# A change to a kernel

A Trainium2 kernel in Tile for eight cores. Each change is traced through the code before it is run; then its result is given, and at the end why.

## The inputs

From the reference program:

~~~python
D_MODEL = 1024
BATCH = 1
SEQ = 256
DEPTH = 1
CHUNK = 64
HEAD_DIM = 64
FOX_HEADS = 8
HGRN_HEADS = 8
FOX_WIDTH = FOX_HEADS * HEAD_DIM
HGRN_WIDTH = HGRN_HEADS * HEAD_DIM
N_BRANCHES = 2
Q_BLOCK = 128
N_EXPERTS = 16
N_GROUPS = 4
EXPERTS_PER_GROUP = N_EXPERTS // N_GROUPS
TOP_K = 2
D_EXPERT = D_MODEL
MOE_BLOCK = 512
LN_EPS = 1e-5
RMS_EPS = 1e-6
MASK_VALUE = -1e30
ALPHA = (2 * DEPTH) ** 0.25
BETA = (8 * DEPTH) ** -0.25
IN_SIZES = (FOX_WIDTH, FOX_WIDTH, FOX_WIDTH, FOX_HEADS, HGRN_WIDTH, HGRN_WIDTH, HGRN_WIDTH, HGRN_WIDTH, N_BRANCHES * D_MODEL)
N_IN = sum(IN_SIZES)
VALUE_SLOTS = (2, 6)
FOX_F_SLOT = 3
kernel_name = 'hybrid_fox_hgrn2_grouped_moe_deepnorm'
_drawn_inputs = setup_float32
def setup_float32(seed: int = 0) -> dict:
    key = jax.random.key(0)
    ks = jax.random.split(key, 24)
    nrm = jax.random.normal
    f32 = jnp.float32
    col_scale = jnp.concatenate([jnp.full((s,), BETA if i in VALUE_SLOTS else 1.0, f32) for i, s in enumerate(IN_SIZES)])
    fox_f_off = sum(IN_SIZES[:FOX_F_SLOT])
    b_in = 0.02 * nrm(ks[4], (DEPTH, N_IN), f32)
    b_in = b_in.at[:, fox_f_off:fox_f_off + FOX_HEADS].add(jnp.linspace(1.0, 4.0, FOX_HEADS))
    return {
        'x': nrm(ks[0], (BATCH, SEQ, D_MODEL), f32),
        'ln_in_g': 1.0 + 0.02 * nrm(ks[1], (D_MODEL,), f32),
        'ln_in_b': 0.02 * nrm(ks[2], (D_MODEL,), f32),
        'w_in': nrm(ks[3], (DEPTH, D_MODEL, N_IN), f32) * D_MODEL ** -0.5 * col_scale,
        'b_in': b_in,
        'w_fox_branch': nrm(ks[5], (DEPTH, FOX_WIDTH, D_MODEL), f32) * FOX_WIDTH ** -0.5 * BETA,
        'hgrn_lb_logits': 0.1 * nrm(ks[6], (DEPTH, HGRN_WIDTH), f32),
        'hgrn_norm_g': 1.0 + 0.02 * nrm(ks[7], (DEPTH, HGRN_WIDTH), f32),
        'w_hgrn_branch': nrm(ks[8], (DEPTH, HGRN_WIDTH, D_MODEL), f32) * HGRN_WIDTH ** -0.5 * BETA,
        'w_mix_out': nrm(ks[9], (DEPTH, D_MODEL, D_MODEL), f32) * D_MODEL ** -0.5 * BETA,
        'b_mix_out': 0.02 * nrm(ks[10], (DEPTH, D_MODEL), f32),
        'ln1_g': 1.0 + 0.02 * nrm(ks[11], (DEPTH, D_MODEL), f32),
        'ln1_b': 0.02 * nrm(ks[12], (DEPTH, D_MODEL), f32),
        'router_w': nrm(ks[13], (D_MODEL, N_EXPERTS), f32) * D_MODEL ** -0.5,
        'router_b': 0.01 * nrm(ks[14], (N_EXPERTS,), f32),
        'expert_w1': nrm(ks[15], (DEPTH, N_EXPERTS, D_MODEL, D_EXPERT), f32) * D_MODEL ** -0.5,
        'expert_w3': nrm(ks[16], (DEPTH, N_EXPERTS, D_MODEL, D_EXPERT), f32) * D_MODEL ** -0.5 * BETA,
        'expert_w2': nrm(ks[17], (DEPTH, N_EXPERTS, D_EXPERT, D_MODEL), f32) * D_EXPERT ** -0.5 * BETA,
        'ln2_g': 1.0 + 0.02 * nrm(ks[18], (DEPTH, D_MODEL), f32),
        'ln2_b': 0.02 * nrm(ks[19], (DEPTH, D_MODEL), f32),
    }
def setup_float32(seed=0):
    import zlib
    import numpy as np
    out = dict(_drawn_inputs(seed))
    spreads = {}
    factors = {'hgrn_norm_g': 22.971,
     'ln2_g': 24.3,
     'ln2_b': 23.848,
     'b_mix_out': 2.724,
     'router_b': 2.692}
    for name, (base, spread) in spreads.items():
        noise = np.random.default_rng([zlib.crc32(name.encode()), seed]).standard_normal(out[name].shape)
        drawn = base * np.exp(spread * noise) if base else spread * noise
        out[name] = __import__('jax').numpy.asarray(drawn.astype(out[name].dtype))
    for name, factor in factors.items():
        out[name] = (out[name] * factor).astype(out[name].dtype)
    return out
def setup_inputs():
    return {k: jnp.asarray(v).astype(jnp.bfloat16) for k, v in setup_float32(0).items()}
~~~

## The kernel

This version passes the check below.

~~~python
import ml_dtypes
import numpy as np
import concourse.bass as bass
from concourse import mybir
F32 = mybir.dt.float32
BF = mybir.dt.bfloat16
AF = mybir.ActivationFunctionType
OP = mybir.AluOpType
AX = mybir.AxisListType
GROUPS = [list(range(8))]
ALPHA = 2.0 ** 0.25
LN_EPS = 1e-5
RMS_EPS = 1e-6
CAP = 64
KORD = (0, 5, 1, 6, 2, 7, 3, 4)
WARM = 44
G1, G2, G3, G4 = 9, 16, 23, 25
PIECES = ((0, 512), (512, 768), (768, 1024))
ET = mybir.EngineType
LNEXP = "natural_log_exp_and_others"
ALL8 = ("core_a", "core_b", "hbm")
def input_shard_spec():
    return {
        "w_fox_branch": (None, None, ALL8),
        "w_hgrn_branch": (None, None, ALL8),
        "hgrn_norm_g": (None, ALL8),
        "w_mix_out": (None, ALL8, None),
        "expert_w1": (None, ALL8, None, None),
        "expert_w3": (None, ALL8, None, None),
        "expert_w2": (None, ALL8, None, None),
    }
def _consts():
    i = np.arange(128)
    r, c = i[:, None], i[None, :]
    cols = {}
    cols["U"] = (r <= c)
    levels = []
    masks = []
    for j in range(7):
        m = 64 >> j
        ref = (i // (2 * m)) * 2 * m + m - 1
        right = i > ref
        M = np.zeros((128, 128))
        for t in range(128):
            if right[t]:
                M[ref[t] + 1 : t + 1, t] = 1
            else:
                M[t + 1 : ref[t] + 1, t] = 1
        levels.append(M)
        tr = i[right]
        masks.append(((r // (2 * m)) == (tr[None, :] // (2 * m))) & (~right[:, None]))
    seq = [
        ("U", r <= c),
        ("L4", levels[4]), ("L5", levels[5]), ("L6", levels[6]),
        ("M70", r > c),
        ("L0", levels[0]), ("L1", levels[1]), ("L2", levels[2]), ("L3", levels[3]),
        ("LM", np.concatenate(masks, 1)),
        ("SU", r < c),
        ("MASK", np.where(c > r, -1e30, 0.0)),
        ("B64", ((r // 64) == (c // 64)) / 64.0),
        ("TOK", ((r % 32) == (c % 32)) / 1024.0),
        ("SEL", np.concatenate([((r % 16) == (np.arange(32)[None, :] - 16 * t)) for t in range(2)], 1)),
    ]
    off, arrs, o = {}, [], 0
    for n, a in seq:
        off[n] = o
        arrs.append(np.asarray(a, dtype=np.float64))
        o += a.shape[1]
    C = np.concatenate(arrs, 1).astype(ml_dtypes.bfloat16)
    ident = np.concatenate([np.eye(128), (np.arange(128)[:, None] == np.arange(128)[None, :] // 32)], 1).astype(ml_dtypes.bfloat16)
    own = np.zeros((8, 128, 2, 32))
    for s in range(8):
        for t in range(2):
            for p in range(16):
                tok = 32 * s + 16 * t + p
                own[s, tok % 128, tok // 128, 16 * t + p] = 1
    return off, C, ident, own.reshape(8, 128, 64).astype(ml_dtypes.bfloat16)
def kernel(tc, ins, outs):
    nc = tc.nc
    out = outs[0]
    PS = bass.MemoryType.PSUM
    off, Cn, identn, ownn = _consts()
    c_dram = nc.inline_tensor(Cn, name="kconst")
    i_dram = nc.inline_tensor(identn, name="kident")
    o_dram = nc.inline_tensor(ownn, name="kown")
    NC = Cn.shape[1]
    V, S, T, G = nc.vector, nc.scalar, nc.tensor, nc.gpsimd
    with (
        tc.tile_pool(name="sb", bufs=1) as sb,
        tc.tile_pool(name="ps", bufs=8, space=PS) as psp,
        tc.manual_schedule(engines={ET.PE, ET.Activation, ET.DVE, ET.SP}),
    ):
        def bank(name, dt=F32):
            return psp.tile([128, 512 if dt == F32 else 1024], dt, name=name, tag="b")
        S.preload_act_table_set(LNEXP)
        x = ins["x"]
        xs = sb.tile([128, 2, 1024], BF, name="xs")
        nc.sync.dma_start(out=xs[:, 0, :], in_=x[0, 0:128, :])
        nc.scalar.dma_start(out=xs[:, 1, :], in_=x[0, 128:256, :])
        ident = sb.tile([128, 256], BF, name="ident")
        nc.scalar.dma_start(out=ident[:], in_=i_dram[:, :])
        lnrow = sb.tile([16, 128], BF, name="lnrow")
        G.dma_start(out=lnrow[0:8, :], in_=ins["ln_in_g"].rearrange("(a b) -> a b", b=128))
        G.dma_start(out=lnrow[8:16, :], in_=ins["ln_in_b"].rearrange("(a b) -> a b", b=128))
        spid = nc.sync.partition_id()
        gpid = nc.gpsimd.partition_id()
        w_in = ins["w_in"]
        W = sb.tile([128, 8, 706], BF, name="W")
        bro = sb.tile([1, 706], BF, name="bro")
        b_in = ins["b_in"]
        V.memset(W[:, :, 193:194], 0.0)
        V.memset(bro[:, 449:450], 0.0)
        SEGS = ((2056, 2, 512, 64, 194), (1536, 1, 0, 1, 192), (1024, 1, 0, 64, 128), (1544, 2, 1536, 64, 322), (0, 2, 512, 64, 0), (3592, 2, 1024, 128, 450))
        def wload(base, nseg, step, n, dst):
            wv = w_in[0].rearrange("(k p) n -> p k n", p=128)
            for s in range(nseg):
                nc.sync.dma_start(
                    out=W[:, :, dst + s * n : dst + (s + 1) * n],
                    in_=wv[:, :, bass.ds(spid * n + (base + s * step), n)],
                )
        def bload(base, nseg, step, n, dst):
            src = b_in[:, bass.ds(gpid * n + base, (nseg - 1) * step + n)]
            if nseg > 1:
                src = bass.AP(src.tensor, src.offset, [src.ap[0], [step, nseg], [1, n]])
                G.dma_start(out=bro[:, dst : dst + nseg * n].rearrange("p (s n) -> p s n", s=nseg), in_=src)
            else:
                G.dma_start(out=bro[:, dst : dst + n], in_=src)
        for a in SEGS[:5]:
            wload(*a)
        for a in ((1544, 4, 512, 64, 192), (0, 3, 512, 64, 0), (1536, 1, 0, 1, 448), (3592, 2, 1024, 128, 450)):
            bload(*a)
        ngrow = sb.tile([1, 64], BF, name="ngrow")
        G.dma_start(out=ngrow[:], in_=ins["hgrn_norm_g"][:, :])
        vrow = sb.tile([4, 7, 256], BF, name="vrow")
        VN = ("ln_in_g", "ln_in_b", "b_mix_out", "ln1_g", "ln1_b", "ln2_g", "ln2_b")
        for i_, n in enumerate(VN):
            v = ins[n]
            v = (v if len(v.shape) == 1 else v[0]).rearrange("(q c) -> q c", q=4)
            G.dma_start(out=vrow[:, i_, :], in_=v)
        cst = sb.tile([128, NC], BF, name="cst")
        nc.sync.dma_start(out=cst[:], in_=c_dram[:, :])
        wload(*SEGS[5])
        own = sb.tile([128, 64], BF, name="own")
        nc.sync.dma_start(out=own[:], in_=o_dram[bass.ds(spid, 1), :, :].rearrange("o p f -> (o p) f"))
        WB = sb.tile([128, 8, 128], BF, name="WB")
        nc.sync.dma_start(out=WB[0:64], in_=ins["w_fox_branch"][0].rearrange("(r c) n -> c r n", c=64))
        nc.sync.dma_start(out=WB[64:128], in_=ins["w_hgrn_branch"][0].rearrange("(r c) n -> c r n", c=64))
        WM = sb.tile([128, 1024], BF, name="WM")
        nc.sync.dma_start(out=WM[:], in_=ins["w_mix_out"][0])
        RW = sb.tile([128, 8, 16], BF, name="RW")
        nc.sync.dma_start(out=RW[:], in_=ins["router_w"].rearrange("(k p) e -> p k e", p=128))
        rbrow = sb.tile([1, 16], BF, name="rbrow")
        nc.sync.dma_start(out=rbrow[:], in_=ins["router_b"].rearrange("(o e) -> o e", o=1))
        EW = {}
        chunks = []
        for nm in ("expert_w1", "expert_w3", "expert_w2"):
            for e in range(2):
                EW[nm, e] = sb.tile([128, 8, 1024], BF, name=f"{nm}_{e}")
        def wchunk(nm, e, k0, k1, c0, c1):
            src = ins[nm][0, e].rearrange("(k p) n -> p k n", p=128)
            ch = nc.sync.dma_start(out=EW[nm, e][:, k0:k1, c0:c1], in_=src[:, k0:k1, c0:c1])
            chunks.append(ch)
        plan = []
        for nm, e in (("expert_w1", 0), ("expert_w3", 0), ("expert_w1", 1), ("expert_w3", 1)):
            for k in range(8):
                plan.append((nm, e, k, k + 1, 0, 1024))
        for (c0, c1), ks in zip(PIECES, (((0, 4), (4, 8)), ((0, 8),), ((0, 4), (4, 8)))):
            for k, kn in ks:
                for e in range(2):
                    plan.append(("expert_w2", e, k, kn, c0, c1))
        def load_chunks(upto, *insts):
            first = len(chunks)
            for a in plan[first:upto]:
                wchunk(*a)
            for inst in insts if upto > first else ():
                tc.add_manual_dep(chunks[first].ins, inst.ins.name, mybir.DependencyInfo(mybir.DependencyClass.Sync, mybir.DependencyReason.DATA), reason="pace")
        load_chunks(G1)
        def cc(name, n=128):
            return cst[:, off[name] : off[name] + n]
        ones = sb.tile([128, 128], BF, name="ones")
        V.memset(ones[:], 1.0)
        eps_ln = sb.tile([128, 1], F32, name="eps_ln")
        V.memset(eps_ln[:], LN_EPS)
        eps_rms = sb.tile([128, 1], F32, name="eps_rms")
        V.memset(eps_rms[:], RMS_EPS)
        one_c = sb.tile([128, 1], F32, name="one_c")
        V.memset(one_c[:], 1.0)
        ones256 = sb.tile([1, 256], BF, name="ones256")
        V.memset(ones256[:], 1.0)
        vpid = nc.vector.partition_id()
        iot = sb.tile([128, CAP], F32, name="iot")
        G.iota(iot[:], [[1, CAP]], base=256, channel_multiplier=0, allow_small_or_imprecise_dtypes=True)
        def warm(n, ref=None):
            wp = bank("wp")
            for _ in range(n):
                T.matmul(wp[:, 0:128], ones[:], ones[:], start=True, stop=True)
        lnp = bank("lnp", BF)
        lngb = sb.tile([128, 16], F32, name="lngb")
        xh = sb.tile([128, 2, 1024], BF, name="xh")
        warm(66)
        T.transpose(lnp[:, 0:16], lnrow[:], ident[0:16, 0:16])
        ptk = [(bank(f"pt{kg}", BF), kg, n) for kg, n in ((0, 4), (4, 1), (5, 3))]
        pt = [b_[:, 256 * j : 256 * j + 256] for b_, _, n in ptk for j in range(n)]
        st = [sb.tile([128, 2, 6], F32, name=f"st{t}") for t in range(2)]
        mv = [sb.tile([128, 2], F32, name=f"mv{t}") for t in range(2)]
        rs = [sb.tile([128, 1], F32, name=f"rs{t}") for t in range(2)]
        def bn(t, j):
            V.bn_stats(out=st[t][:, j, :], in_=xs[:, t, 512 * j : 512 * j + 512])
        def rstd(t):
            V.bn_aggr(out=mv[t][:], in_=st[t][:].rearrange("p a b -> p (a b)"))
            S.activation(out=rs[t][:], in_=mv[t][:, 1:2], func=AF.Ln, bias=eps_ln[:], scale=1.0)
            S.activation(out=rs[t][:], in_=rs[t][:], func=AF.Exp, scale=-0.5)
        def normed(t):
            V.tensor_scalar(xh[:, t, :], xs[:, t, :], mv[t][:, 0:1], rs[t][:, 0:1], OP.subtract, OP.mult)
            for kk in range(8):
                T.transpose(pt[kk][:, 128 * t : 128 * t + 128], xh[:, t, 128 * kk : 128 * kk + 128], ident[:, 0:128])
            warm(8)
        bn(0, 0)
        bn(0, 1)
        rstd(0)
        bn(1, 0)
        normed(0)
        bn(1, 1)
        rstd(1)
        V.tensor_copy(lngb[:], lnp[:, 0:16])
        normed(1)
        xT = sb.tile([128, 8, 256], BF, name="xT")
        for kk in KORD:
            src = pt[kk]
            if kk < 5:
                V.tensor_scalar(xT[:, kk, :], src, lngb[:, kk : kk + 1], lngb[:, 8 + kk : 9 + kk], OP.mult, OP.add)
            else:
                S.activation(out=xT[:, kk, :], in_=src, func=AF.Identity, bias=lngb[:, 8 + kk : 9 + kk], scale=lngb[:, kk : kk + 1])
        tokp = bank("tokp")
        tv = tokp[:, 0:388].rearrange("p (t n) -> p t n", t=2)
        dm = [bank("dm0"), bank("dm1"), None]
        DCOL = ((194, 256), (322, 192), (386, 384))
        def dmajor(qi, ks):
            c0, b0 = DCOL[qi]
            for k in ks:
                for h in range(2):
                    o = dm[qi][64 * h : 64 * h + 64, 0:128]
                    if k < 8:
                        T.matmul(o, W[:, k, c0 : c0 + 64], xT[:, k, 128 * h : 128 * h + 128], start=(k == KORD[0]), stop=False)
                    else:
                        T.matmul(o, bro[:, b0 : b0 + 64], ones[0:1, :], start=False, stop=True)
        for ks in (KORD[:4], KORD[4:]):
            for k in ks:
                for t in range(2):
                    T.matmul(tv[:, t, :], xT[:, k, 128 * t : 128 * t + 128], W[:, k, 128:322], start=(k == 0 and t == 0), stop=False)
            if 0 in ks:
                dmajor(0, ks)
        for t in range(2):
            T.matmul(tv[:, t, 0:64], ones[0:1, :], bro[:, 128:192], start=False, stop=False)
            T.matmul(tv[:, t, 64:66], ones[0:1, :], bro[:, 448:450], start=False, stop=False)
            T.matmul(tv[:, t, 66:194], ones[0:1, :], bro[:, 256:384], start=False, stop=(t == 1))
        dmajor(0, KORD[4:] + (8,))
        dmajor(1, KORD + (8,))
        qkp = bank("qkp")
        for k in range(8):
            T.matmul(qkp[:, 0:256], W[:, k, 0:128], xT[:, k, :], start=(k == 0), stop=False)
        T.matmul(qkp[:, 0:256], bro[:, 0:128], ones256[:], start=False, stop=True)
        za = sb.tile([128, 2, 66], F32, name="za")
        zr = sb.tile([128, 2, 66], F32, name="zr")
        sph = sb.tile([128, 2, 66], BF, name="sph")
        spl = sb.tile([128, 2, 66], BF, name="spl")
        xc = sb.tile([128, 3, 128], F32, name="xc")
        sg = sb.tile([128, 3, 128], F32, name="sg")
        kq = sb.tile([128, 3, 128], BF, name="kq")
        sgx = sb.tile([128, 2, 128], F32, name="sgx")
        vF = sb.tile([128, 2, 64], BF, name="vF")
        vH = sb.tile([128, 2, 64], BF, name="vH")
        tokc = sb.tile([128, 128], F32, name="tokc")
        S.activation(out=za[:], in_=tv[:, :, 64:130], func=AF.Abs)
        S.activation(out=za[:], in_=za[:], func=AF.Exp, scale=-1.0)
        S.activation(out=za[:], in_=za[:], func=AF.Ln, bias=one_c[:])
        V.tensor_scalar(zr[:], tv[:, :, 64:130], -1.0, 0.0, OP.mult, OP.max)
        V.tensor_scalar(xc[:, 0, :], dm[0][:, 0:128], -1.0, -40.0, OP.mult, OP.max)
        V.tensor_scalar(xc[:, 1, :], dm[1][:, 0:128], -40.0, None, OP.max)
        V.tensor_tensor(zr[:], zr[:], za[:], OP.add)
        V.tensor_copy(sph[:], zr[:])
        V.tensor_tensor(spl[:], zr[:], sph[:], OP.subtract)
        S.activation(out=sg[:, 0:2, :], in_=xc[:, 0:2, :], func=AF.Exp, scale=-1.0)
        S.activation(out=sg[:, 0:2, :], in_=sg[:, 0:2, :], func=AF.Ln, bias=one_c[:])
        S.activation(out=kq[:, 0, :], in_=sg[:, 0, :], func=AF.Exp, scale=-1.0)
        S.activation(out=sgx[:, 0, :], in_=sg[:, 1, :], func=AF.Exp, scale=-1.0)
        V.tensor_copy(vH[:], tv[:, :, 130:194])
        V.tensor_copy(vF[:], tv[:, :, 0:64])
        hgn = sb.tile([128, 128], F32, name="hgn")
        EA, EB = bank("EA"), bank("EB")
        for dst, cos in ((EA, (off["L0"], off["L0"])), (EB, (off["L4"], off["U"]))):
            for hl, sp_ in enumerate((sph, spl)):
                for h in range(2):
                    T.matmul(dst[64 * h : 64 * h + 64, :], sp_[:, h, 2:66], cst[:, cos[h] : cos[h] + 512], start=(hl == 0), stop=(hl == 1))
        ngp = bank("ngp")
        dm[2] = bank("dm2")
        spb = sb.tile([128, 4, 128], BF, name="spb")
        G.tensor_copy(spb[:, 0:2, :], sph[:, :, 0:1].broadcast_to([128, 2, 128]))
        G.tensor_copy(spb[:, 2:4, :], spl[:, :, 0:1].broadcast_to([128, 2, 128]))
        D = sb.tile([128, 8, 128], BF, name="D", tag="s_D")
        KD = sb.tile([128, 8, 128], BF, name="KD", tag="s_KD")
        QD = sb.tile([128, 8, 128], BF, name="QD", tag="s_QD")
        kx = sb.tile([128, 128], BF, name="kx")
        qT = sb.tile([64, 256], BF, name="qT")
        kT = sb.tile([64, 256], BF, name="kT")
        gg = sb.tile([128, 128], F32, name="gg")
        V.tensor_tensor(kq[:, 1, :], sgx[:, 0, :], dm[1][:, 0:128], OP.mult)
        S.activation(out=qT[:], in_=qkp[0:64, 0:256], func=AF.Copy, scale=0.125)
        for a, E_ in enumerate((EA, EB)):
            sl = slice(4 * a, 4 * a + 4)
            S.activation(out=D[:, sl, :], in_=E_[:].rearrange("p (a b) -> p a b", a=4), func=AF.Exp, scale=-1.0)
            if a:
                S.activation(out=kT[:], in_=qkp[64:128, 0:256], func=AF.Copy)
            V.tensor_tensor(KD[:, sl, :], D[:, sl, :], kq[:, 0:1, :].broadcast_to([128, 4, 128]), OP.mult)
            V.tensor_tensor(QD[:, sl, :], D[:, sl, :], kq[:, 1:2, :].broadcast_to([128, 4, 128]), OP.mult)
        V.tensor_copy(kx[64:128, :], KD[0:64, 7, :])
        def slot(h, j):
            return j if j < 4 else (j if h == 0 else j + 1)
        def right(ap, m):
            return ap.rearrange("p (n two m) -> p n two m", two=2, m=m)[:, :, 1, :]
        PT = [bank(f"PT{h}") for h in range(2)]
        scp, PD, PD0 = bank("scp"), bank("PD"), bank("PD0")
        scs = (scp[:, 0:128], scp[:, 128:384])
        PDs = (PD0[:, 0:128], PD[:, 0:128])
        def gla_scores(j):
            m = 64 >> j
            for h in range(2):
                sl = slot(h, j)
                hp = slice(64 * h, 64 * h + 64)
                T.matmul(
                    PT[h][:, 64 * j : 64 * j + 64].rearrange("p (n m) -> p n m", m=m),
                    KD[hp, sl, :], right(QD[hp, sl, :], m), start=True, stop=True,
                )
        for qb in (1, 0):
            sc, n = scs[qb], 128 * (qb + 1)
            for t in range(qb + 1):
                for hl in range(2):
                    T.matmul(sc[:, 128 * t : 128 * t + 128], spb[:, 2 * hl + t, :], cc("U"), start=(qb == 1 and t == 0 and hl == 0), stop=False)
                    if t == 0 and qb == 1:
                        T.matmul(sc[:, 128:256], spb[:, 2 * hl + t, :], ones[:], start=False, stop=False)
            T.matmul(sc[:, n - 128 : n], ident[:, 0:128], cc("MASK"), start=False, stop=False)
        for qb in (1, 0):
            sc, n = scs[qb], 128 * (qb + 1)
            T.matmul(sc[:, 0:n], qT[:, 128 * qb : 128 * qb + 128], kT[:, 0:n], start=False, stop=(qb == 0))
        for h in range(2):
            hp = slice(64 * h, 64 * h + 64)
            T.matmul(PDs[h], kq[hp, 0, :], kq[hp, 1, :], start=True, stop=True)
        for j in range(4):
            gla_scores(j)
        for h in range(2):
            T.matmul(ngp[64 * h : 64 * h + 64, 0:1], ngrow[:, :], ones[0:1, 0:1], start=True, stop=True)
        dmajor(2, KORD + (8,))
        for j in range(4, 7):
            gla_scores(j)
        T.matmul(PD[:, 128:256], kx[64:128, :], QD[64:128, 4, :], start=True, stop=True)
        gp = bank("gp")
        def gates(gi, k0, k1):
            o = gp[:, 256 * gi : 256 * gi + 256]
            for k in range(k0, k1):
                if k < 8:
                    T.matmul(o, W[:, k, 450 + 128 * gi : 578 + 128 * gi], xT[:, k, :], start=(k == 0), stop=False)
                else:
                    T.matmul(o, bro[:, 450 + 128 * gi : 578 + 128 * gi], ones256[:], start=False, stop=True)
        AT = sb.tile([128, 2, 448], BF, name="AT")
        AD = sb.tile([128, 3, 128], BF, name="AD")
        oTp = bank("oTp")
        msp = bank("msp")[:, 0:128]
        ptb = bank("ptb", BF)
        ptps = (ptb[:, 256:384], ptb[:, 0:256])
        nm = [sb.tile([128, 1], F32, name=f"nm{qb}") for qb in range(2)]
        sm = [sb.tile([128, 1], F32, name=f"sm{qb}") for qb in range(2)]
        pe = [sb.tile([128, 128 * (qb + 1)], F32, name=f"pe{qb}") for qb in range(2)]
        pb = [sb.tile([128, 128 * (qb + 1)], BF, name=f"pb{qb}") for qb in range(2)]
        pT = [sb.tile([128, 128 * (qb + 1)], BF, name=f"pT{qb}") for qb in range(2)]
        def gla_out(h):
            o = oTp[64 * h : 64 * h + 64, 0:128]
            T.matmul(o, vH[:, h, :], AD[:, h, :], start=True, stop=False)
            if h == 1:
                T.matmul(o, vH[:, 0, :], AD[:, 2, :], start=False, stop=False)
            for j in range(7):
                m = 64 >> j
                T.matmul(
                    right(o, m), vH[:, h, :], AT[:, h, 64 * j : 64 * j + 64].rearrange("p (n m) -> p n m", m=m),
                    start=False, stop=(j == 6),
                )
        def fox_max(qb):
            V.tensor_reduce(nm[qb][:], scs[qb], AX.X, OP.max, negate=True)
            S.activation(out=pe[qb][:], in_=scs[qb], func=AF.Exp, bias=nm[qb][:], scale=1.0, accum_out=sm[qb][:])
        def fox_norm(qb):
            V.reciprocal(sm[qb][:], sm[qb][:])
            (V, G)[qb].tensor_scalar(pb[qb][:], pe[qb][:], sm[qb][:, 0:1], None, OP.mult)
        def fox_trans(qb):
            for kb in range(qb + 1):
                T.transpose(ptps[qb][:, 128 * kb : 128 * kb + 128], pb[qb][:, 128 * kb : 128 * kb + 128], ident[:, 0:128])
            S.activation(out=pT[qb][:], in_=ptps[qb], func=AF.Copy)
        sq = sb.tile([128, 128], BF, name="sq")
        og = sb.tile([128, 128], F32, name="og")
        rr = sb.tile([128, 128], F32, name="rr")
        oF = bank("oF")[0:64, 0:256]
        fox_max(1)
        ng = sb.tile([128, 1], F32, name="ng")
        V.tensor_copy(ng[:], ngp[:, 0:1])
        V.tensor_scalar(xc[:, 2, :], dm[2][:, 0:128], -40.0, None, OP.max)
        S.activation(out=sg[:, 2, :], in_=xc[:, 2, :], func=AF.Exp, scale=-1.0)
        S.activation(out=sg[:, 2, :], in_=sg[:, 2, :], func=AF.Ln, bias=one_c[:])
        S.activation(out=sgx[:, 1, :], in_=sg[:, 2, :], func=AF.Exp, scale=-1.0)
        S.activation(out=AD[:, 2, :], in_=PD[:, 128:256], func=AF.Copy)
        V.tensor_tensor(AT[:, 0, :], PT[0][:, 0:448], cst[:, off["LM"] : off["LM"] + 448], OP.mult)
        V.tensor_tensor(AD[:, 0, :], PDs[0], ident[:, 0:128], OP.mult)
        fox_norm(1)
        V.tensor_tensor(AD[:, 1, :], PDs[1], ident[:, 0:128], OP.mult)
        V.tensor_tensor(AT[:, 1, :], PT[1][:, 0:448], cst[:, off["LM"] : off["LM"] + 448], OP.mult)
        fox_max(0)
        fox_norm(0)
        V.tensor_scalar(hgn[:], dm[2][:, 0:128], ng[:, 0:1], None, OP.mult)
        G.tensor_tensor(gg[:], sgx[:, 1, :], hgn[:], OP.mult)
        gates(0, 0, 4)
        gla_out(0)
        gates(0, 4, 6)
        fox_trans(1)
        gates(0, 6, 9)
        gla_out(1)
        gates(1, 0, 1)
        S.activation(out=sq[:], in_=oTp[:, 0:128], func=AF.Square)
        V.tensor_tensor(og[:], oTp[:, 0:128], gg[:], OP.mult)
        fox_trans(0)
        T.matmul(msp, cc("B64"), sq[:], start=True, stop=True)
        S.activation(out=rr[:], in_=msp, func=AF.Ln, bias=eps_rms[:])
        S.activation(out=rr[:], in_=rr[:], func=AF.Exp, scale=-0.5)
        for qb in (1, 0):
            for kb in range(qb + 1):
                T.matmul(oF[:, 128 * qb : 128 * qb + 128], vF[:, kb, :], pT[qb][:, 128 * kb : 128 * kb + 128], start=(kb == 0), stop=(kb == qb))
        gates(1, 1, 9)
        snd = sb.tile([128, 256], BF, name="snd")
        for h in range(2):
            hp = slice(64 * h, 64 * h + 64)
            snd_i = V.tensor_tensor(snd[64:128, 128 * h : 128 * h + 128], og[hp, :], rr[hp, :], OP.mult)
        snd_j = S.activation(out=snd[0:64, :], in_=oF, func=AF.Copy)
        load_chunks(G2, snd_i, snd_j)
        oall = sb.tile([128, 8, 256], BF, name="oall")
        def allgather(dst, src, pat):
            with tc.collective(replica_groups=GROUPS, shared_outs=[d for d in dst], sems=1) as c:
                (r,) = c.sems
                tot = 0
                for d, s_ in zip(dst, src):
                    tot += c.remote_dma_broadcast_einops(d, s_, remote_sem=r, repeat=pat)
                c.wait_inc(r, tot, acquire=[d for d in dst])
        def alltoall(dst, src, pat):
            with tc.collective(replica_groups=GROUPS, shared_outs=[dst], sems=1) as c:
                (r,) = c.sems
                tot = c.remote_dma_broadcast_einops(dst, src, remote_sem=r, rearrange=pat)
                c.wait_inc(r, tot, acquire=[dst])
        allgather([oall[:]], [snd[:]], "R p f -> S p R f")
        gt = sb.tile([128, 512], F32, name="gt", tag="s_gt")
        V.tensor_scalar(gt[:], gp[:], -40.0, None, OP.max)
        S.activation(out=gt[:], in_=gt[:], func=AF.Exp, scale=-1.0)
        S.activation(out=gt[:], in_=gt[:], func=AF.Ln, bias=one_c[:])
        S.activation(out=gt[:], in_=gt[:], func=AF.Exp, scale=-1.0)
        vecs = {}
        for i_ in range(0, 7, 2):
            n = min(2, 7 - i_)
            vp = bank(f"vp{i_}")
            T.matmul(vp[:, 0 : 256 * n], ident[0:4, 128:256], vrow[:, i_ : i_ + n, :], start=True, stop=True)
            vt = sb.tile([128, n, 256], BF, name=f"vt{i_}")
            if i_ < 4:
                V.tensor_copy(vt[:], vp[:, 0 : 256 * n].rearrange("p (a b) -> p a b", a=n))
            else:
                S.activation(out=vt[:], in_=vp[:, 0 : 256 * n].rearrange("p (a b) -> p a b", a=n), func=AF.Copy)
            for a in range(n):
                vecs[VN[i_ + a]] = vt[:, a, :]
        rp = bank("rp")
        for q in range(4):
            for t in range(2):
                T.matmul(rp[32 * q : 32 * q + 32, 0:256], own[:, 32 * t : 32 * t + 32], xh[:, t, 256 * q : 256 * q + 256], start=(t == 0), stop=(t == 1))
        res = sb.tile([128, 256], F32, name="res")
        V.tensor_tensor(res[:], rp[:, 0:256], vecs["ln_in_g"], OP.mult)
        V.tensor_tensor(res[:], res[:], vecs["ln_in_b"], OP.add)
        V.scalar_tensor_tensor(res[:], res[:], ALPHA, vecs["b_mix_out"], OP.mult, OP.add)
        V.tensor_copy(tokc[:], cc("TOK"))
        warm(8)
        yF, yH = bank("yF"), bank("yH")
        for r in range(8):
            T.matmul(yF[:, 0:256], WB[0:64, r, :], oall[0:64, r, :], start=(r == 0), stop=(r == 7))
            T.matmul(yH[:, 0:256], WB[64:128, r, :], oall[64:128, r, :], start=(r == 0), stop=(r == 7))
        m1 = sb.tile([128, 256], F32, name="m1")
        m2 = sb.tile([128, 256], F32, name="m2")
        mx = sb.tile([128, 256], BF, name="mx")
        V.tensor_tensor(m1[:], yF[:, 0:256], gt[:, 0:256], OP.mult)
        V.tensor_tensor(m2[:], yH[:, 0:256], gt[:, 256:512], OP.mult)
        tok = "f (s t p) -> f s t p"
        V.tensor_tensor(mx[:].rearrange("f (t s p) -> f s t p", t=2, p=16), m1[:].rearrange(tok, t=2, p=16), m2[:].rearrange(tok, t=2, p=16), OP.add)
        zs = sb.tile([128, 2, 1024], BF, name="zs")
        zs_is = []
        def evac(dst, src, i):
            if i % 2 == 0:
                return V.tensor_copy(dst, src)
            return S.activation(out=dst, in_=src, func=AF.Copy)
        for t in range(2):
            for n in range(2):
                zp = bank(f"zp{t}{n}")
                T.matmul(zp[:], mx[:, 128 * t : 128 * t + 128], WM[:, 512 * n : 512 * n + 512], start=True, stop=True)
                zs_is.append(evac(zs[:, t, 512 * n : 512 * n + 512], zp[:], n))
        load_chunks(G3, *zs_is)
        zr1 = sb.tile([128, 2, 1024], BF, name="zr1")
        alltoall(zr1[:].rearrange("p t f -> p (t f)"), zs[:].rearrange("p t f -> p (t f)"), "R (S p) f -> S (R p) f")
        def reduce_quarter(p, src, q):
            for t in range(2):
                T.matmul(p[32 * q : 32 * q + 32, 0:256], cst[:, off["SEL"] + 32 * t : off["SEL"] + 32 * t + 32], src[:, t, 256 * q : 256 * q + 256], start=(t == 0), stop=(t == 1))
        def reduce_rows(src, name):
            p = bank(name)
            for q in range(4):
                reduce_quarter(p, src, q)
            return p
        def layer_norm_rows(z, sums, g, b, name):
            junk = sb.tile([128, 256], BF, name=name + "_j", tag="ln_j")
            S.activation(out=junk[:], in_=z[:], func=AF.Square, accum_out=sums[:, 1:2])
            sp = bank(name + "_sp")
            T.matmul(sp[:, 0:2], tokc[:], sums[:], start=True, stop=True)
            rv = sb.tile([128, 1], F32, name=name + "_rv")
            mt = sb.tile([128, 2], F32, name=name + "_mt")
            V.tensor_copy(mt[:], sp[:, 0:2])
            V.scalar_tensor_tensor(rv[:], mt[:, 0:1], mt[:, 0:1], mt[:, 1:2], OP.mult, OP.subtract)
            u = sb.tile([128, 256], F32, name=name + "_u", tag="ln_u")
            V.scalar_tensor_tensor(u[:], z[:], mt[:, 0:1], g, OP.subtract, OP.mult)
            S.activation(out=rv[:], in_=rv[:], func=AF.Ln, bias=eps_ln[:], scale=-1.0)
            S.activation(out=rv[:], in_=rv[:], func=AF.Exp, scale=-0.5)
            o = sb.tile([128, 256], BF, name=name + "_o")
            V.scalar_tensor_tensor(o[:], u[:], rv[:, 0:1], b, OP.mult, OP.add)
            return o
        z1p = reduce_rows(zr1, "z1p")
        z1 = sb.tile([128, 256], F32, name="z1")
        s1 = sb.tile([128, 2], F32, name="s1")
        V.scalar_tensor_tensor(z1[:], z1p[:, 0:256], 1.0, res[:], OP.mult, OP.add, accum_out=s1[:, 0:1])
        x1 = layer_norm_rows(z1, s1, vecs["ln1_g"], vecs["ln1_b"], "l1")
        XW = 1024
        X = sb.tile([32, XW], BF, name="X")
        xis = []
        for q in range(4):
            src, dst = x1[32 * q : 32 * q + 32, :], X[:, 256 * q : 256 * q + 256]
            if q % 2 == 0:
                xi = G.tensor_copy(dst, src)
            else:
                xi = S.activation(out=dst, in_=src, func=AF.Copy)
            if q >= 2:
                xis.append(xi)
        xtp = bank("xtp", BF)
        for j in range(2):
            T.transpose(xtp[:, 128 * j : 128 * j + 128], x1[:, 128 * j : 128 * j + 128], ident[:, 0:128])
        x1T = sb.tile([128, 2, 128], BF, name="x1T")
        V.tensor_copy(x1T[:], xtp[:, 0:256].rearrange("p (j t) -> p j t", j=2))
        lgp = bank("lgp")
        for q in range(4):
            for j in range(2):
                T.matmul(lgp[0:32, 0:16], x1T[:, j, 32 * q : 32 * q + 32], RW[:, 2 * q + j, :], start=(q == 0 and j == 0), stop=False)
        T.matmul(lgp[0:32, 0:16], ones[0:1, 0:32], rbrow[:], start=False, stop=True)
        lg = sb.tile([32, 4, 4], F32, name="lg")
        lg_i = V.tensor_copy(lg[:], lgp[0:32, 0:16].rearrange("p (g e) -> p g e", g=4))
        load_chunks(G4, lg_i)
        gm = sb.tile([32, 4], F32, name="gm")
        V.tensor_reduce(gm[:], lg[:], AX.X, OP.max)
        m1x = sb.tile([32, 1], F32, name="m1x")
        V.tensor_reduce(m1x[:], gm[:], AX.X, OP.max)
        V.tensor_scalar(gm[:], gm[:], m1x[:, 0:1], -1e30, OP.is_lt, OP.mult)
        V.tensor_tensor(lg[:], lg[:], gm[:].unsqueeze(2).broadcast_to([32, 4, 4]), OP.add)
        t8 = sb.tile([32, 8], F32, name="t8")
        V.max(t8[:], lg[:].rearrange("p g e -> p (g e)"))
        nm1 = sb.tile([32, 1], F32, name="nm1")
        V.tensor_scalar(nm1[:], m1x[:], -1.0, None, OP.mult)
        ew = sb.tile([32, 16], F32, name="ew")
        S.activation(out=ew[:], in_=lg[:].rearrange("p g e -> p (g e)"), func=AF.Exp, bias=nm1[:], scale=1.0)
        S.preload_act_table_set("silu_and_others")
        den = sb.tile([32, 1], F32, name="den")
        V.scalar_tensor_tensor(ew[:], lg[:].rearrange("p g e -> p (g e)"), t8[:, 1:2], ew[:], OP.is_ge, OP.mult, accum_out=den[:])
        V.reciprocal(den[:], den[:])
        gw = sb.tile([32, 16], BF, name="gw")
        gw_i = V.tensor_scalar(gw[:], ew[:], den[:, 0:1], None, OP.mult)
        load_chunks(len(plan), gw_i)
        warm(WARM)
        XA = sb.tile([128, 2, XW], BF, name="XA")
        GA = sb.tile([128, 2, 16], BF, name="GA")
        with tc.collective(replica_groups=GROUPS, shared_outs=[XA[:, 0, :], XA[:, 1, :], GA[:, 0, :], GA[:, 1, :]], sems=2) as c:
            rx, rg = c.sems
            nx = ng_ = 0
            for t in range(2):
                nx += c.remote_dma_broadcast_einops(XA[:, t, :], X[16 * t : 16 * t + 16, :], remote_sem=rx, repeat="R p f -> S (R p) f")
            for t in range(2):
                ng_ += c.remote_dma_broadcast_einops(GA[:, t, :], gw[16 * t : 16 * t + 16, :], remote_sem=rg, repeat="R p f -> S (R p) f")
            c.wait_inc(rg, ng_, acquire=[GA[:, 0, :], GA[:, 1, :]])
            c.wait_inc(rx, nx, acquire=[XA[:, 0, :], XA[:, 1, :]])
        own_g = GA[:, :, bass.ds(vpid * 2, 2)]
        mk = sb.tile([128, 2, 2], BF, name="mk")
        V.tensor_scalar(mk[:], own_g, 0.0, None, OP.is_gt)
        go = sb.tile([128, 2, 2], F32, name="go")
        V.tensor_copy(go[:], own_g)
        rkp = bank("rkp")
        T.matmul(rkp[:, 0:4], cc("SU"), mk[:].rearrange("p t e -> p (t e)"), start=True, stop=False)
        T.matmul(rkp[:, 2:4], ones[:], mk[:, 0, :], start=False, stop=True)
        warm(14)
        rk = sb.tile([128, 4], F32, name="rk")
        V.scalar_tensor_tensor(rk[:], mk[:].rearrange("p t e -> p (t e)"), 256.0, rkp[:, 0:4], OP.mult, OP.add)
        P = sb.tile([128, 4, CAP], BF, name="P")
        V.tensor_tensor(P[:], iot[:].unsqueeze(1).broadcast_to([128, 4, CAP]), rk[:].unsqueeze(2).broadcast_to([128, 4, CAP]), OP.is_equal)
        xg = sb.tile([128, 8, 128], BF, name="xg", tag="s_D")
        for kg in range(2):
            xp = bank(f"xp{kg}")
            for k in range(4):
                kk = 4 * kg + k
                for t in range(2):
                    T.matmul(xp[:, 128 * k : 128 * k + 128], XA[:, t, 128 * kk : 128 * kk + 128], P[:, 2 * t : 2 * t + 2, :].rearrange("p e s -> p (e s)"), start=(t == 0), stop=(t == 1))
            evac(xg[:, 4 * kg : 4 * kg + 4, :], xp[:].rearrange("p (k s) -> p k s", k=4), kg)
        warm(8)
        yp = [[bank(f"yp{n}{a}") for a in range(2)] for n in range(3)]
        hTs = []
        for e in range(2):
            hp_ = {}
            for nm in ("expert_w1", "expert_w3"):
                hb = bank(f"h_{nm}_{e}")
                hp_[nm] = hb
                for m in range(8):
                    for k in range(8):
                        T.matmul(hb[:, CAP * m : CAP * m + CAP], EW[nm, e][:, k, 128 * m : 128 * m + 128], xg[:, k, CAP * e : CAP * e + CAP], start=(k == 0), stop=(k == 7))
                if e == 0 and nm == "expert_w1":
                    PG = sb.tile([128, 4, CAP], BF, name="PG")
                    V.tensor_tensor(PG[:], P[:], go[:].rearrange("p t e -> p (t e)").unsqueeze(2).broadcast_to([128, 4, CAP]), OP.mult)
                    pgp = bank("pgp", BF)
                    for t in range(2):
                        T.transpose(pgp[:, 128 * t : 128 * t + 128], PG[:, 2 * t : 2 * t + 2, :].rearrange("p e s -> p (e s)"), ident[:, 0:128])
                    PGT = sb.tile([128, 256], BF, name="PGT")
                    V.tensor_copy(PGT[:], pgp[:, 0:256])
            hs = sb.tile([128, 512], F32, name=f"hs{e}", tag="s_gt" if e == 0 else "hs1")
            S.activation(out=hs[:], in_=hp_["expert_w1"][:], func=AF.Silu)
            hT = sb.tile([128, 8, CAP], BF, name=f"hT{e}")
            for a in range(2):
                sl = slice(256 * a, 256 * a + 256)
                V.tensor_tensor(hT[:].rearrange("p m s -> p (m s)")[:, sl], hs[:, sl], hp_["expert_w3"][:, sl], OP.mult)
            hTs.append(hT)
        S.preload_act_table_set(LNEXP)
        yb = sb.tile([128, 1024], BF, name="yb", tag="s_KD")
        ys, yr = zs, zr1
        def scatter(n):
            c0, c1 = PIECES[n]
            w = (c1 - c0) // 2
            for a in range(2):
                evac(yb[:, c0 + w * a : c0 + w * a + w], yp[n][a][:, 0:w], a)
            for t in range(2):
                sp = bank(f"sp{t}{n}")
                T.matmul(sp[:, 0 : c1 - c0], PGT[:, 128 * t : 128 * t + 128], yb[:, c0:c1], start=True, stop=True)
                evac(ys[:, t, c0:c1], sp[:, 0 : c1 - c0], t)
        for n, (c0, c1) in enumerate(PIECES):
            w = (c1 - c0) // 2
            for m in range(8):
                for a in range(2):
                    for e in range(2):
                        T.matmul(yp[n][a][CAP * e : CAP * e + CAP, 0:w], hTs[e][:, m, :], EW["expert_w2", e][:, m, c0 + w * a : c0 + w * a + w], start=(m == 0), stop=(m == 7))
                if n and m == 3:
                    scatter(n - 1)
        scatter(2)
        z2p = bank("z2p")
        z2 = sb.tile([128, 256], F32, name="z2")
        s2 = sb.tile([128, 2], F32, name="s2")
        with tc.collective(replica_groups=GROUPS, shared_outs=[yr[:, :, c0:c1] for c0, c1 in PIECES], sems=3) as c:
            for n, (c0, c1) in enumerate(PIECES):
                inc = c.remote_dma_broadcast_einops(yr[:, :, c0:c1], ys[:, :, c0:c1], remote_sem=c.sems[n], rearrange="R (S p) t f -> S (R p) t f")
                c.wait_inc(c.sems[n], inc, acquire=[yr[:, :, c0:c1]])
                for q in range(c0 // 256, c1 // 256):
                    reduce_quarter(z2p, yr, q)
                hp = slice(c0 // 8, c1 // 8)
                V.scalar_tensor_tensor(z2[hp, :], x1[hp, :], ALPHA, z2p[hp, 0:256], OP.mult, OP.add, accum_out=s2[hp, 0:1])
        o2 = layer_norm_rows(z2, s2, vecs["ln2_g"], vecs["ln2_b"], "l2")
        ov = out[0].rearrange("(r i) f -> i r f", r=8)
        parts = [slice(0, 64), slice(64, 128)]
        with tc.collective(replica_groups=GROUPS, shared_outs=[oall[p_, :, :] for p_ in parts], sems=2) as c:
            incs = [c.remote_dma_broadcast_einops(oall[p_, :, :], o2[p_, :], remote_sem=c.sems[n], repeat="R p f -> S p R f") for n, p_ in enumerate(parts)]
            for n, p_ in enumerate(parts):
                c.wait_inc(c.sems[n], incs[n], acquire=[oall[p_, :, :]])
        for q in range(4):
            (nc.sync if q % 2 == 0 else nc.scalar).dma_start(out=ov[:, :, 256 * q : 256 * q + 256], in_=oall[32 * q : 32 * q + 32, :, :])
~~~

## The check

Each version is built for the chip and then run in the instruction-level simulator with its race detector on. The run must end, and the outputs must be finite and agree with the reference within bounds. A version can fail by a data race, a semaphore race, a deadlock, NaN or inf, wrong values, a read of memory that it has not written, or a refusal by the build. The simulator fills memory that was never written with NaN and refuses most reads of bytes that still belong to an earlier tile. Tile gives a tile its slot at its first write; tiles of one tag take their slots in the order in which the code first writes them, while other ready work may be reordered; a deadlock over slots is found when the kernel is built.

## Change 1, to the kernel above

~~~diff
--- before.py
+++ after.py
@@ -14,7 +14,7 @@
 CAP = 64
 KORD = (0, 5, 1, 6, 2, 7, 3, 4)
 WARM = 44
-G1, G2, G3, G4 = 9, 16, 23, 25
+G1, G2, G3, G4 = 10, 17, 25, 27
 PIECES = ((0, 512), (512, 768), (768, 1024))
 ET = mybir.EngineType
 LNEXP = "natural_log_exp_and_others"
@@ -56,9 +56,9 @@
         ("L0", levels[0]), ("L1", levels[1]), ("L2", levels[2]), ("L3", levels[3]),
         ("LM", np.concatenate(masks, 1)),
         ("SU", r < c),
-        ("MASK", np.where(c > r, -1e30, 0.0)),
-        ("B64", ((r // 64) == (c // 64)) / 64.0),
-        ("TOK", ((r % 32) == (c % 32)) / 1024.0),
+        ("B64", ((r // 64) == (c // 64))),
+        ("TOK", ((r % 32) == (c % 32)) * 1.0),
+        ("Q4", r == c // 32),
         ("SEL", np.concatenate([((r % 16) == (np.arange(32)[None, :] - 16 * t)) for t in range(2)], 1)),
     ]
     off, arrs, o = {}, [], 0
@@ -66,8 +66,8 @@
         off[n] = o
         arrs.append(np.asarray(a, dtype=np.float64))
         o += a.shape[1]
-    C = np.concatenate(arrs, 1).astype(ml_dtypes.bfloat16)
-    ident = np.concatenate([np.eye(128), (np.arange(128)[:, None] == np.arange(128)[None, :] // 32)], 1).astype(ml_dtypes.bfloat16)
+    C = np.concatenate(arrs, 1).astype(np.uint8)
+    ident = np.eye(128).astype(ml_dtypes.bfloat16)
     own = np.zeros((8, 128, 2, 32))
     for s in range(8):
         for t in range(2):
@@ -97,7 +97,7 @@
         xs = sb.tile([128, 2, 1024], BF, name="xs")
         nc.sync.dma_start(out=xs[:, 0, :], in_=x[0, 0:128, :])
         nc.scalar.dma_start(out=xs[:, 1, :], in_=x[0, 128:256, :])
-        ident = sb.tile([128, 256], BF, name="ident")
+        ident = sb.tile([128, 128], BF, name="ident")
         nc.scalar.dma_start(out=ident[:], in_=i_dram[:, :])
         lnrow = sb.tile([16, 128], BF, name="lnrow")
         G.dma_start(out=lnrow[0:8, :], in_=ins["ln_in_g"].rearrange("(a b) -> a b", b=128))
@@ -137,8 +137,9 @@
             v = ins[n]
             v = (v if len(v.shape) == 1 else v[0]).rearrange("(q c) -> q c", q=4)
             G.dma_start(out=vrow[:, i_, :], in_=v)
+        cst8 = sb.tile([128, NC], mybir.dt.uint8, name="cst8")
+        nc.sync.dma_start(out=cst8[:], in_=c_dram[:, :])
         cst = sb.tile([128, NC], BF, name="cst")
-        nc.sync.dma_start(out=cst[:], in_=c_dram[:, :])
         wload(*SEGS[5])
         own = sb.tile([128, 64], BF, name="own")
         nc.sync.dma_start(out=own[:], in_=o_dram[bass.ds(spid, 1), :, :].rearrange("o p f -> (o p) f"))
@@ -147,8 +148,8 @@
         nc.sync.dma_start(out=WB[64:128], in_=ins["w_hgrn_branch"][0].rearrange("(r c) n -> c r n", c=64))
         WM = sb.tile([128, 1024], BF, name="WM")
         nc.sync.dma_start(out=WM[:], in_=ins["w_mix_out"][0])
-        RW = sb.tile([128, 8, 16], BF, name="RW")
-        nc.sync.dma_start(out=RW[:], in_=ins["router_w"].rearrange("(k p) e -> p k e", p=128))
+        RW = sb.tile([128, 4, 32], BF, name="RW")
+        nc.sync.dma_start(out=RW[:], in_=ins["router_w"].rearrange("(q p j) e -> p q (j e)", q=4, j=2))
         rbrow = sb.tile([1, 16], BF, name="rbrow")
         nc.sync.dma_start(out=rbrow[:], in_=ins["router_b"].rearrange("(o e) -> o e", o=1))
         EW = {}
@@ -164,7 +165,7 @@
         for nm, e in (("expert_w1", 0), ("expert_w3", 0), ("expert_w1", 1), ("expert_w3", 1)):
             for k in range(8):
                 plan.append((nm, e, k, k + 1, 0, 1024))
-        for (c0, c1), ks in zip(PIECES, (((0, 4), (4, 8)), ((0, 8),), ((0, 4), (4, 8)))):
+        for (c0, c1), ks in zip(PIECES, (((0, 4), (4, 8)), ((0, 8),), ((0, 4), (4, 6), (6, 8)))):
             for k, kn in ks:
                 for e in range(2):
                     plan.append(("expert_w2", e, k, kn, c0, c1))
@@ -179,6 +180,8 @@
             return cst[:, off[name] : off[name] + n]
         ones = sb.tile([128, 128], BF, name="ones")
         V.memset(ones[:], 1.0)
+        negi = sb.tile([128, 128], BF, name="negi")
+        G.tensor_scalar(negi[:], ident[:], -1e30, None, OP.mult)
         eps_ln = sb.tile([128, 1], F32, name="eps_ln")
         V.memset(eps_ln[:], LN_EPS)
         eps_rms = sb.tile([128, 1], F32, name="eps_rms")
@@ -187,7 +190,14 @@
         V.memset(one_c[:], 1.0)
         ones256 = sb.tile([1, 256], BF, name="ones256")
         V.memset(ones256[:], 1.0)
+        ones_f = sb.tile([1, 128], F32, name="ones_f")
+        V.memset(ones_f[:], 1.0)
+        eps_row = sb.tile([1, 2], F32, name="eps_row")
+        V.memset(eps_row[:, 0:1], 0.0)
+        V.memset(eps_row[:, 1:2], LN_EPS)
         vpid = nc.vector.partition_id()
+        for c0, c1 in ((0, off["L0"]), (off["L0"], off["LM"]), (off["LM"], NC)):
+            G.tensor_copy(cst[:, c0:c1], cst8[:, c0:c1])
         iot = sb.tile([128, CAP], F32, name="iot")
         G.iota(iot[:], [[1, CAP]], base=256, channel_multiplier=0, allow_small_or_imprecise_dtypes=True)
         def warm(n, ref=None):
@@ -338,7 +348,7 @@
                     T.matmul(sc[:, 128 * t : 128 * t + 128], spb[:, 2 * hl + t, :], cc("U"), start=(qb == 1 and t == 0 and hl == 0), stop=False)
                     if t == 0 and qb == 1:
                         T.matmul(sc[:, 128:256], spb[:, 2 * hl + t, :], ones[:], start=False, stop=False)
-            T.matmul(sc[:, n - 128 : n], ident[:, 0:128], cc("MASK"), start=False, stop=False)
+            T.matmul(sc[:, n - 128 : n], negi[:], cc("SU"), start=False, stop=False)
         for qb in (1, 0):
             sc, n = scs[qb], 128 * (qb + 1)
             T.matmul(sc[:, 0:n], qT[:, 128 * qb : 128 * qb + 128], kT[:, 0:n], start=False, stop=(qb == 0))
@@ -421,7 +431,7 @@
         gates(0, 6, 9)
         gla_out(1)
         gates(1, 0, 1)
-        S.activation(out=sq[:], in_=oTp[:, 0:128], func=AF.Square)
+        S.activation(out=sq[:], in_=oTp[:, 0:128], func=AF.Square, scale=0.125)
         V.tensor_tensor(og[:], oTp[:, 0:128], gg[:], OP.mult)
         fox_trans(0)
         T.matmul(msp, cc("B64"), sq[:], start=True, stop=True)
@@ -460,7 +470,7 @@
         for i_ in range(0, 7, 2):
             n = min(2, 7 - i_)
             vp = bank(f"vp{i_}")
-            T.matmul(vp[:, 0 : 256 * n], ident[0:4, 128:256], vrow[:, i_ : i_ + n, :], start=True, stop=True)
+            T.matmul(vp[:, 0 : 256 * n], cst[0:4, off["Q4"] : off["Q4"] + 128], vrow[:, i_ : i_ + n, :], start=True, stop=True)
             vt = sb.tile([128, n, 256], BF, name=f"vt{i_}")
             if i_ < 4:
                 V.tensor_copy(vt[:], vp[:, 0 : 256 * n].rearrange("p (a b) -> p a b", a=n))
@@ -476,7 +486,7 @@
         V.tensor_tensor(res[:], rp[:, 0:256], vecs["ln_in_g"], OP.mult)
         V.tensor_tensor(res[:], res[:], vecs["ln_in_b"], OP.add)
         V.scalar_tensor_tensor(res[:], res[:], ALPHA, vecs["b_mix_out"], OP.mult, OP.add)
-        V.tensor_copy(tokc[:], cc("TOK"))
+        V.tensor_scalar(tokc[:], cc("TOK"), 1.0 / 1024.0, None, OP.mult)
         warm(8)
         yF, yH = bank("yF"), bank("yH")
         for r in range(8):
@@ -515,14 +525,13 @@
             junk = sb.tile([128, 256], BF, name=name + "_j", tag="ln_j")
             S.activation(out=junk[:], in_=z[:], func=AF.Square, accum_out=sums[:, 1:2])
             sp = bank(name + "_sp")
-            T.matmul(sp[:, 0:2], tokc[:], sums[:], start=True, stop=True)
+            T.matmul(sp[:, 0:2], ones_f[:], eps_row[:], start=True, stop=False)
+            T.matmul(sp[:, 0:2], tokc[:], sums[:], start=False, stop=True)
             rv = sb.tile([128, 1], F32, name=name + "_rv")
-            mt = sb.tile([128, 2], F32, name=name + "_mt")
-            V.tensor_copy(mt[:], sp[:, 0:2])
-            V.scalar_tensor_tensor(rv[:], mt[:, 0:1], mt[:, 0:1], mt[:, 1:2], OP.mult, OP.subtract)
+            V.tensor_scalar(rv[:], sp[:, 0:1], sp[:, 0:1], -1.0, OP.mult, OP.mult)
             u = sb.tile([128, 256], F32, name=name + "_u", tag="ln_u")
-            V.scalar_tensor_tensor(u[:], z[:], mt[:, 0:1], g, OP.subtract, OP.mult)
-            S.activation(out=rv[:], in_=rv[:], func=AF.Ln, bias=eps_ln[:], scale=-1.0)
+            V.scalar_tensor_tensor(u[:], z[:], sp[:, 0:1], g, OP.subtract, OP.mult)
+            S.activation(out=rv[:], in_=sp[:, 1:2], func=AF.Ln, bias=rv[:], scale=1.0)
             S.activation(out=rv[:], in_=rv[:], func=AF.Exp, scale=-0.5)
             o = sb.tile([128, 256], BF, name=name + "_o")
             V.scalar_tensor_tensor(o[:], u[:], rv[:, 0:1], b, OP.mult, OP.add)
@@ -545,13 +554,13 @@
                 xis.append(xi)
         xtp = bank("xtp", BF)
         for j in range(2):
-            T.transpose(xtp[:, 128 * j : 128 * j + 128], x1[:, 128 * j : 128 * j + 128], ident[:, 0:128])
+            T.transpose(xtp[:, 128 * j : 128 * j + 128], x1[:, j:256:2], ident[:, 0:128])
         x1T = sb.tile([128, 2, 128], BF, name="x1T")
         V.tensor_copy(x1T[:], xtp[:, 0:256].rearrange("p (j t) -> p j t", j=2))
         lgp = bank("lgp")
         for q in range(4):
             for j in range(2):
-                T.matmul(lgp[0:32, 0:16], x1T[:, j, 32 * q : 32 * q + 32], RW[:, 2 * q + j, :], start=(q == 0 and j == 0), stop=False)
+                T.matmul(lgp[0:32, 0:16], x1T[:, j, 32 * q : 32 * q + 32], RW[:, q, 16 * j : 16 * j + 16], start=(q == 0 and j == 0), stop=False)
         T.matmul(lgp[0:32, 0:16], ones[0:1, 0:32], rbrow[:], start=False, stop=True)
         lg = sb.tile([32, 4, 4], F32, name="lg")
         lg_i = V.tensor_copy(lg[:], lgp[0:32, 0:16].rearrange("p (g e) -> p g e", g=4))
@@ -668,8 +677,8 @@
                 V.scalar_tensor_tensor(z2[hp, :], x1[hp, :], ALPHA, z2p[hp, 0:256], OP.mult, OP.add, accum_out=s2[hp, 0:1])
         o2 = layer_norm_rows(z2, s2, vecs["ln2_g"], vecs["ln2_b"], "l2")
         ov = out[0].rearrange("(r i) f -> i r f", r=8)
-        parts = [slice(0, 64), slice(64, 128)]
-        with tc.collective(replica_groups=GROUPS, shared_outs=[oall[p_, :, :] for p_ in parts], sems=2) as c:
+        parts = [slice(32 * q, 32 * q + 32) for q in range(4)]
+        with tc.collective(replica_groups=GROUPS, shared_outs=[oall[p_, :, :] for p_ in parts], sems=4) as c:
             incs = [c.remote_dma_broadcast_einops(oall[p_, :, :], o2[p_, :], remote_sem=c.sems[n], repeat="R p f -> S p R f") for n, p_ in enumerate(parts)]
             for n, p_ in enumerate(parts):
                 c.wait_inc(c.sems[n], incs[n], acquire=[oall[p_, :, :]])
~~~

### Trace

1. The hunks, in order.
- `G1, G2, G3, G4` become 10, 17, 25, 27.
- `_consts`: "MASK" is dropped, "Q4" added, B64 and TOK become 0/1.
- `C` becomes uint8 and `ident` shrinks to 128 columns, in tile and DRAM.
- `cst8` (uint8) receives the DMA. `cst` (BF) is filled by three `G.tensor_copy`.
- `RW` becomes [128, 4, 32] with a new row order.
- The last `expert_w2` piece has three k ranges.
- New tiles are `negi`, `ones_f` and `eps_row`. The mask matmul uses `negi` and "SU".
- `sq` takes scale 0.125. The `vp` matmuls use Q4 in `cst`. `tokc` gets its 1/1024 on DVE.
- `layer_norm_rows`: a K=1 matmul seeds `sp`, `mt` is gone, and `sp` is read from PSUM directly.
- The router transposes read `x1[:, j:256:2]`.
- The final gather has four parts of 32 partitions and `sems=4`.

2. Pacing. `plan` has 4*8 = 32 entries for w1/w3. Piece 0 adds 2*2, piece 1 adds 2, piece 2 adds 3*2, total 44. The calls cover 0..9, 10..16, 17..24, 25..26 and 27..43, so none is empty and `chunks[first]` exists each time. The ranges (0,4), (4,6), (6,8) cover k 0..7 of columns 768..1023. Can a chunk wait on an instruction that needs a later chunk? `snd_i`, `zs_is`, `lg_i` and `gw_i` use no expert weight. Closed.

3. Constants. Is any value outside 0/1 truncated by `astype(np.uint8)`? U, the levels, M70, the LM masks, SU, B64, TOK (`* 1.0`), Q4 and SEL are all 0 or 1. No negative or fractional entry is left. Width: U, L4-L6, M70, L0-L3 are 9*128 = 1152, LM is 7*64 = 448, SU/B64/TOK/Q4 are 512, SEL is 64, so NC = 2176. `off["L0"]` = 640 and `off["LM"]` = 1152. The copies cover 0..640, 640..1152 and 1152..2176, hence all columns. `r == c // 32` broadcasts to [128, 128]. The order before LM is unchanged, so the 512-column reads from L0, L4 and U see the same levels.

4. Who writes `cst` before its first read, the `EA` matmuls? The Pool copies stand above them in the code and read `cst8`, loaded on SP. Tile orders the reader behind them. GpSimd works SBUF to SBUF and uint8 to bf16 is a cast in a copy, not a casting DMA; the DMA is uint8 to uint8. Can Pool block itself? The copies wait for an SP load whose predecessors are loads with no wait on Pool compute. `spb` later waits on DVE, which reaches `sph` without `cst`. No cycle.

5. The mask. `T.matmul(sc[:, n - 128 : n], negi[:], cc("SU"), ...)` computes `negi.T @ SU`, which is -1e30 where r < c and a zero elsewhere. The former MASK was -1e30 where c > r, the same set. -1e30 is finite in bf16. `negi` is written by Pool from `ident`, both SBUF. The flags and column ranges stay, so the accumulation group is unchanged.

6. Scales. `Square(0.125 x)` = x²/64, and B64 sums 64 rows with weight 1: the old mean square. The scaling is a power of two, so bf16 rounding moves nothing. `tokc` = 0/1 times 1/1024, exact in F32. Q4 rows 0..3 give row q on columns 32q..32q+31, the pattern formerly in `ident[0:4, 128:256]`. The remaining `ident` reads stay inside 0:128.

7. Router. The view `(q p j) e -> p q (j e)` gives row 256q + 2p + j at `RW[p, q, 16j + e]`, and j, e merge because the row length is 16. `x1` holds feature 256q + c at partition 32q + token. `x1[:, j:256:2]` has 128 elements for j = 0 (0..254) and for j = 1 (1..255). After transposing, partition p holds c = 2p + j. The matmul pairs `x1T[:, j, 32q..]` with `RW[:, q, 16j : 16j + 16]`: q=0, j=0, p=0 gives feature 0 on both sides; q=3, j=1, p=127 gives 768 + 254 + 1 = 1023 on both. The j=1 source starts on 2 bytes, which the Trainium skill's SBUF page allows for bf16. The PSUM output stays unit-step with 128 elements, so transposed pairs stay aligned words.

8. Layer norm values. `ones_f` [1,128] with `eps_row` [1,2] = (0, 1e-5) writes (0, eps) to all 128 partitions with start=True. `tokc` with `sums` then adds (mean, E[z²]). Both matmuls cover the same two columns and 128 partitions, so the second adds where the bits are set. Both operand pairs are F32. `rv` = mean * mean * -1, and Ln takes `sp[:, 1:2]` + `rv` = E[z²] + eps - mean², the former value. The Exp with -0.5 follows. Is `eps_row` fully written? The two memsets cover columns 0 and 1.

9. Operand legality there. `V.tensor_scalar(rv[:], sp[:, 0:1], sp[:, 0:1], -1.0, ...)` reads PSUM as tensor and as pointer scalar. The Trainium skill's PSUM page allows one PSUM tensor input and says that pointer scalars do not count. `u` has tensors `z` and `g` in SBUF and one PSUM pointer scalar. Both SBUF tensors start at partition 0. The ACT Ln takes a PSUM input and an SBUF bias; its output overwrites `rv`, one element per partition, read by the same instruction.

10. Bank conflict? DVE reads `sp[:, 0:1]` for `u` while ACT reads `sp[:, 1:2]`: same bank, two engines. The PSUM page warns that read against read also collides. Formerly only DVE read this bank. Both accesses name the one tile `sp`, and Tile's tracking orders any same-bank pair of two engines within a tensor. ACT therefore waits for the `u` instruction, listed before it. No cycle: `u` needs only `z`, `sp`, `g`. Closed, at a cost in time only.

11. PSUM slots. `sp` lives until Ln reads it instead of until the `mt` copy. The next banks are `xtp` and `lgp`, and Ln depends on no later bank. Its first write is now the K=1 matmul, in the same place in the tag order. No slot deadlock.

12. Row tiles: the K=1 and K=128 matmuls both start at row 0 and form one group, issued one after the other. The skill's collision is between different row tiles of one tiling mode, and these two start on the same row group. Closed.

13. Final gather. The parts are 0..31, 32..63, 64..95 and 96..127, with `c.sems[n]` for n = 0..3, one semaphore per part and one wait each on its own increment. The slices cover all partitions and match the later `oall[32 * q : 32 * q + 32]` DMAs. Each transfer writes disjoint partitions of `oall`, all listed in `shared_outs`. The pattern is unchanged.

14. Space. Growth: 2176 (`cst8`) - 256 + 256 + 512 + 32 (`eps_row`) - 64 (two `mt`), about 2.6 KiB. Summing all tags gives about 204,400 bytes against about 208 KiB, over 8 KiB clear.

15. Weighing. Each rewrite is algebraically equal and every new name is written before its read. The riskiest new access is the pair of `sp` reads by DVE and ACT in one bank, closed by the ordering within one PSUM tile; next are the PSUM pointer scalars, closed by the PSUM page. No fault is met. The forecast is a pass, with some doubt over builder checks on PSUM scalars.

Verdict before the run: it passes the check (chance of passing: 86 in 100).

### Result

The version passed the check.

## Why change 1 passed

A near version deadlocked:

~~~text
concourse.bass_interp.DeadlockException: Deadlock detected!
Tile cst_143 (needed by I-187, InstTensorCopy from kernel.py::195) is waiting for a slot of tag 'cst' (without tag= or offset=, a tile's tag is its name) of pool 'sb' (bufs=1); all of that tag's slots are held by cst_141.
If the tiles on a line above must be live at the same time, raise bufs= for their tag or give some of them another tag.
~~~

From that version to this one:

~~~diff
--- before.py
+++ after.py
@@ -138,5 +138,5 @@
             v = (v if len(v.shape) == 1 else v[0]).rearrange("(q c) -> q c", q=4)
             G.dma_start(out=vrow[:, i_, :], in_=v)
-        cst8 = sb.tile([128, NC], mybir.dt.uint8, name="cst")
+        cst8 = sb.tile([128, NC], mybir.dt.uint8, name="cst8")
         nc.sync.dma_start(out=cst8[:], in_=c_dram[:, :])
         cst = sb.tile([128, NC], BF, name="cst")
@@ -191,4 +191,9 @@
         ones256 = sb.tile([1, 256], BF, name="ones256")
         V.memset(ones256[:], 1.0)
+        ones_f = sb.tile([1, 128], F32, name="ones_f")
+        V.memset(ones_f[:], 1.0)
+        eps_row = sb.tile([1, 2], F32, name="eps_row")
+        V.memset(eps_row[:, 0:1], 0.0)
+        V.memset(eps_row[:, 1:2], LN_EPS)
         vpid = nc.vector.partition_id()
         for c0, c1 in ((0, off["L0"]), (off["L0"], off["LM"]), (off["LM"], NC)):
@@ -521,11 +526,11 @@
             S.activation(out=junk[:], in_=z[:], func=AF.Square, accum_out=sums[:, 1:2])
             sp = bank(name + "_sp")
-            T.matmul(sp[:, 0:2], tokc[:], sums[:], start=True, stop=True)
+            T.matmul(sp[:, 0:2], ones_f[:], eps_row[:], start=True, stop=False)
+            T.matmul(sp[:, 0:2], tokc[:], sums[:], start=False, stop=True)
             rv = sb.tile([128, 1], F32, name=name + "_rv")
-            mt = sp[:, 0:2]
-            V.scalar_tensor_tensor(rv[:], mt[:, 0:1], mt[:, 0:1], mt[:, 1:2], OP.mult, OP.subtract)
+            V.tensor_scalar(rv[:], sp[:, 0:1], sp[:, 0:1], -1.0, OP.mult, OP.mult)
             u = sb.tile([128, 256], F32, name=name + "_u", tag="ln_u")
-            V.scalar_tensor_tensor(u[:], z[:], mt[:, 0:1], g, OP.subtract, OP.mult)
-            S.activation(out=rv[:], in_=rv[:], func=AF.Ln, bias=eps_ln[:], scale=-1.0)
+            V.scalar_tensor_tensor(u[:], z[:], sp[:, 0:1], g, OP.subtract, OP.mult)
+            S.activation(out=rv[:], in_=sp[:, 1:2], func=AF.Ln, bias=rv[:], scale=1.0)
             S.activation(out=rv[:], in_=rv[:], func=AF.Exp, scale=-0.5)
             o = sb.tile([128, 256], BF, name=name + "_o")
~~~

The change splits the constants into a uint8 tile loaded by DMA and a bf16 tile that three `G.tensor_copy(cst[:, c0:c1], cst8[:, c0:c1])` fill. Both must be live during those copies, in pool `sb` with `bufs=1`. The place most easily broken is `cst8 = sb.tile([128, NC], mybir.dt.uint8, name="cst8")`: its own name gives it its own tag and slot.

The near version wrote `name="cst"` there. The message says that tile `cst_143`, needed by I-187, a tensor copy, waits for the slot of tag `cst`, held by `cst_141`. That first tile can be released only after its readers, the copies, and the first copy cannot start without the second tile's slot. The deciding rule, that without `tag=` or `offset=` a tile's tag is its name, is in the message.

The near version's layer norm also gave `V.scalar_tensor_tensor` two PSUM tensors, `mt[:, 0:1]` and `mt[:, 1:2]`. By the Trainium skill's PSUM page the second reads as zeros. Its build stopped first, so this is not run. Here `V.tensor_scalar(rv[:], sp[:, 0:1], sp[:, 0:1], ...)` has one PSUM tensor and a pointer scalar, and ACT takes `sp[:, 1:2]` as its only tensor.

The trace in hindsight. The forecast was right. Steps 4, 9 and 10 carry most of it: the copies order `cst` before its readers, PSUM pointer scalars do not count as tensor inputs, and both readers name one tile `sp`. The gap is in step 4: it never asks whether `cst8` and `cst` have separate slots, which is what the near version's deadlock turns on. Step 14 counts `cst8` as extra space, which implies it without saying so. Its total recounts to 204,416 bytes, about 8,400 under the limit of about 212,800. The pass settles step 15's doubt about builder checks on PSUM scalars. It does not show what the chip does with them.

To carry over. When a change converts one tile into another in a `bufs=1` pool, check that source and destination have different tags, the tag being the name where neither `tag=` nor `offset=` is given, because the copy needs both slots at once.
